# A change to a kernel

A Trainium2 kernel in raw Bass. Each change is traced through the code before it is run; then its result is given, and at the end why.

## The inputs

From the reference program:

~~~python
D_MODEL = 1024
BATCH = 1
SEQ = 256
DEPTH = 1
D_MIX = D_MODEL
HEAD_DIM = 64
SB_HEADS = 8
SB_WIDTH = SB_HEADS * HEAD_DIM
SG_HEADS = 8
SG_WIDTH = SG_HEADS * HEAD_DIM
D_IN = 3 * SB_WIDTH + 2 * SG_WIDTH
CHUNK = 128
Q_BLOCK = 128
N_GROUPS = 4
EXPERTS_PER_GROUP = 8
TOP_K = 2
D_EXPERT = 512
EPS = 1e-6
D_CONV = D_MODEL
CONV_A_WIDTH = 31
D_RNN = 1536
N_RNN_HEADS = 16
RNN_HEAD_DIM = D_RNN // N_RNN_HEADS
CONV_B_WIDTH = 4
LRU_C = 8.0
D_FF = 4 * D_MODEL
SPLITS = (D_CONV, D_CONV, D_RNN, D_RNN, D_MODEL, D_MODEL)
D_IN_2 = sum(SPLITS)
_drawn_inputs = setup_inputs
def setup_inputs(seed=0):
    out = dict(first_inputs(seed))
    for name, value in second_inputs(seed + 1).items():
        if name != "x":
            out[name + "_2"] = value
    return out
def setup_inputs(seed=0):
    import zlib
    import numpy as np
    out = dict(_drawn_inputs(seed))
    spreads = {}
    factors = {'sg_norm_g': 16.353,
     'b_spatial': 3.195,
     'sb_out_norm_g': 3.114,
     'sg_out_norm_g': 4.006,
     'b_router_group': 16.848,
     'b_router_expert': 22.877,
     'g_mix_2': 4.595,
     'conv_a_b_2': 14.82,
     'ln_g_2': 57.09,
     'ln_b_2': 54.663,
     'b_rg_a_2': 28.069,
     'b_rg_x_2': 51.592,
     'g_mlp_2': 10.375,
     'g_final_2': 23.217,
     'ffn_norm_g': 4.118,
     'b_in_2': 3.745,
     'conv_b_b_2': 3.859}
    for name, (base, spread) in spreads.items():
        noise = np.random.default_rng([zlib.crc32(name.encode()), seed]).standard_normal(out[name].shape)
        drawn = base * np.exp(spread * noise) if base else spread * noise
        out[name] = __import__('jax').numpy.asarray(drawn.astype(out[name].dtype))
    for name, factor in factors.items():
        out[name] = (out[name] * factor).astype(out[name].dtype)
    return out
~~~

## The kernel

This version passes the check below. Parts that the changes do not touch are left out, as marked.

~~~python
from contextlib import ExitStack
import numpy as np
import concourse.bass as bass
from concourse import mybir
F32 = mybir.dt.float32
F32R = mybir.dt.float32r
I32 = mybir.dt.int32
ALU = mybir.AluOpType
ACT = mybir.ActivationFunctionType
AX_X = mybir.AxisListType.X
P = 128
T = 256
TT = T // P
D = 1024
KC = D // P
EPS = 1e-6
HEADS, HEAD_DIM = 8, 64
# ... lines 18 to 26 left out
F_STRIP = D_EXPERT // STRIPS
D_STRIP = D // STRIPS
EXTRA_MAX = 2 * T // SLOTS - 1
BLOCK = 512
SLOT_FLOATS = KC * BLOCK
RING = 6
IN1_BLOCKS = 5
IN1_ORDER = [3, 4, 2, 0, 1]
IN1_HALVES, IN1_HI = 2 * IN1_BLOCKS, 3
VUG_HALVES = 6
PAIRS = HEADS // 2
OUT1_BLOCKS = 2
PRE = IN1_BLOCKS + OUT1_BLOCKS
D_RNN, RNN_HEAD = 1536, 96
RC = D_RNN // P
RG = 4
TAPS_A, TAPS_B = 31, 4
LRU_C = 8.0
D_FF = 4 * D
FC = D_FF // P
HALF = BLOCK // 2
HALF_FLOATS = KC * HALF
C_VA, C_GA, C_XB, C_GB, C_SA, C_SB, ZC = 0, 8, 16, 28, 40, 48, 56
IN2_ORDER = [4, 0] + list(range(8, 14)) + [5, 1, 6, 2, 7, 3] + list(range(14, 28))
IN2_HALVES = len(IN2_ORDER)
IN2_GROUP = 4
Z_BANKS = 4
B_SHORT, B_CONV, B_GA = 4, 6, 7
LRU_AFTER = 3
REST_LRU, REST_SCAN = (16, 17, 18), (22, 23, 24, 25)
RAW, HI = 4, 4
Z_GA, Z_XB, Z_GB, Z_SA, Z_SB = (c - C_GA for c in (C_GA, C_XB, C_GB, C_SA, C_SB))
# ... lines 59 to 65 stand in the diff
B_COMB, B_GATE, B_DOWN, B_TURN, B_GATHER = 0, 2, 4, 6, 7
V_BIN, V_CAB, V_LNG, V_LNB, V_CBB, V_BRA, V_BRX, V_LAM = 0, 56, 64, 72, 80, 92, 104, 116
def build(nc, A, out):
    ctx = ExitStack()
    with ctx:
        def sb(name, shape, dt=F32):
            return ctx.enter_context(nc.sbuf_tensor(name, shape, dt))
        def sem(name):
            return ctx.enter_context(nc.semaphore(name))
        ARENA = 17664
        mem = sb("mem", [P, RING * SLOT_FLOATS + ARENA])
        mem_at = nc.sbuf_base - 4 * (RING * SLOT_FLOATS + ARENA)
        slot = [mem[:, s * SLOT_FLOATS:(s + 1) * SLOT_FLOATS] for s in range(RING)]
        def carver(start, end):
            at = [start]
            def carve(*shape):
                n = int(np.prod(shape))
                view = mem[:, at[0]:at[0] + n]
                at[0] += n
                assert at[0] <= end, (at[0], end)
                if len(shape) == 2:
                    view = view.rearrange("p (a b) -> p a b", a=shape[0])
                if len(shape) == 3:
                    view = view.rearrange("p (a b c) -> p a b c", a=shape[0], b=shape[1])
                return view
            return carve
        a0 = RING * SLOT_FLOATS
        aend = a0 + ARENA
        X = sb("X", [P, TT, D])
        HN = sb("HN", [P, TT, KC, P])
        hn_at = nc.sbuf_base - 4 * TT * D
        HT = sb("HT", [P, KC, T])
        ht_at = nc.sbuf_base - 4 * TT * D
        ident = sb("ident", [P, P])
        mean_ones = sb("mean_ones", [P, P])
# ... lines 101 to 104 left out
        before = masks[:, 3, :]
# ... lines 106 to 127 left out
        PS = ctx.enter_context(nc.psum_tensor("PS", [P, 8, 512], F32))
# ... lines 129 to 155 left out
        Z = c(ZC - KC, T)
        UP = c(KC, PAD + T)
        CU = c(KC, T)
        VB, RB, AB = c(RC, T), c(RC, T), c(RC, T)
# ... lines 160 to 163 left out
        inv_ln = masks[:, 0:2, :].rearrange("p a b -> p (a b)")
        sb_place = Z[:, Z_SB:Z_SB + 6, :].rearrange("p a t -> p (a t)")
# ... lines 166 to 174 left out
        out1_hi = [parts(f"out1_hi{n}", mem_at + 4 * at, KC, HALF)
                   for n, at in enumerate((4 * SLOT_FLOATS, 4 * SLOT_FLOATS + HALF_FLOATS, a0 + D, a0 + D + HALF_FLOATS))]
        z_hi_part = [parts(f"z_hi{n}", mem_at + 4 * s * SLOT_FLOATS, 2, HALF_FLOATS) for n, s in enumerate((3, 0))]
        HT_hi = parts("HT_hi", hn_at, TT, KC, P)
        HT_rest = parts("HT_rest", ht_at, KC, T)
# ... lines 180 to 182 left out
        mlp_hi = [parts(f"mlp_hi{n}", mem_at + 4 * at, SLOT_FLOATS) for n, at in enumerate(mlp_hi_at)]
# ... lines 184 to 188 left out
        a_hi, a_rest = parts("a_hi", at_chunk(Z_GA), KC, T), parts("a_rest", at_cu, KC, T)
        m_hi, m_rest = parts("m_hi", at_chunk(Z_SB), KC, T), parts("m_rest", at_chunk(Z_SA), KC, T)
        wb_hi = [parts(f"wb_hi{n}", at, RC, HALF) for n, at in enumerate((at_vb, at_ab, at_chunk(Z_GB)))]
        wa_hi = [parts(f"wa_hi{n}", at, KC, HALF) for n, at in enumerate((at_up, at_ab, at_chunk(Z_GB + 4), at_vb))]
        wo_hi = [parts(f"wo_hi{n}", at, KC, HALF) for n, at in enumerate((at_chunk(Z_XB), at_chunk(Z_XB + KC), at_chunk(Z_GB + 4), at_chunk(Z_GA)))]
# ... lines 194 to 219 left out
        split_norms = ("attn", "mix", "mix2", "mlp2")
        hT_hi_ready, hT_rest_ready = sem("hT_hi_ready"), sem("hT_rest_ready")
# ... lines 222 to 230 left out
        norms = ["attn", "mix", "ffn", "mix2", "mlp2"]
# ... lines 232 to 259 left out
        sum_ready, v2_ready = sem("sum_ready"), sem("v2_ready")
# ... lines 261 to 263 left out
        mean_ps, centred, sq_ready, var_ps, scaled, a_ready = (
            sem("mean_ps"), sem("centred"), sem("sq_ready"), sem("var_ps"), sem("scaled"), sem("a_ready"))
        y_ps, m_ready = sem("y_ps"), sem("m_ready")
        o_ps, x3_ready = sem("o_ps"), sem("x3_ready")
        f_ps, f_bank_free, f_ready = sem("f_ps"), sem("f_bank_free"), sem("f_ready")
# ... lines 269 to 283 left out
        def gate_place(g, q):
            return PS[:, 3 * (g % 2) + q // 2, (q % 2) * T:(q % 2 + 1) * T]
# ... lines 286 to 290 left out
        def split_count(name, n):
            return 4 * split_norms.index(name) + n + 1
# ... lines 293 to 299 left out
        for half in range(2):
# ... lines 301 to 303 left out
        U_A, U_O = 4, 8
        def late_unit(u):
            load = u if u < U_A else L_A + (u - U_A) // 2
            raw, rest = slot[late_slot[load % 4]], ring_rest[late_slot[load % 4]][:, :]
            if u < U_A:
                views = [v[:, 0:RC * HALF].rearrange("p (k n) -> p k n", n=HALF) for v in (raw, rest)]
                return load, views[0], wb_hi[u % 3][:, :, :], views[1], (y_ps, 2) if u == 3 else None
            if u < U_O:
                hi, free = wa_hi[u - U_A], (None, (y_ps, 4), (y_ps, 6), (y_ps, KC))[u - U_A]
            else:
                hi, free = wo_hi[u - U_O], ((y_ps, KC), None, (y_ps, KC + 6), (y_ps, 2 * KC))[u - U_O]
            return load, half_block(raw, u), hi[:, :, :], half_block(rest, u), free
# ... lines 316 to 319 left out
        def late_used(n):
# ... lines 321 to 324 left out
            if n < L_F:
                return o_ps, 1 + max(WO_ORDER.index((tt, 2 * (n - L_O) + i)) for tt in range(TT) for i in range(2))
            half, b = (n - L_F) // 8, (n - L_F) % 8
            return (f_ps, 16 * half + 4 * (b + 1)) if b < 4 else (w2_used, 4 * half + b - 3)
# ... lines 329 to 338 left out
        def _(sp):
# ... lines 340 to 403 left out
            with sp.Fori(2, EXPERTS // 2) as pair:
                for i, where in enumerate((first, second)):
# ... lines 406 to 439 left out
            for n, src in enumerate(late):
# ... lines 441 to 447 left out
                dst = slot[late_slot[n % 4]][:, 0:rows_ * width].rearrange("p (k n) -> p k n", n=width)
                sp.dma_start(dst, src).then_inc(late_loaded[n % 4], 16)
            sp.wait_ge(fin_ready, 2)
            sp.dma_start(out_d[:, 0, :], fin[:, 0, :]).then_inc(stored, 16)
            for half in range(2):
                at = slice(half * BLOCK, (half + 1) * BLOCK)
# ... lines 454 to 457 left out
        def _(pool):
# ... lines 459 to 476 left out
            nc.gpsimd.memset(mean_ones[:, :], 1.0 / D).then_inc(consts, 1)
            link(nc.gpsimd.iota(iota_i[:, :], pattern=[[1, SLOTS]], base=0, channel_multiplier=0))
            nc.gpsimd.tensor_copy(iota_s[:, :], iota_i[:, :]).then_inc(consts, 1)
            for n in range(4):
                raw, rest = out1_half(n)
# ... lines 482 to 489 left out
                nc.gpsimd.tensor_tensor(rest, raw, out1_hi[n][:, :, :].bitcast(F32), ALU.subtract).then_inc(out1_rest_ready, 1)
# ... lines 491 to 499 left out
            for bd, w in ((BDA, A["w_rg_a_2"]), (BDX, A["w_rg_x_2"])):
                heads = w[0].rearrange("(g h) i j -> h i g j", g=RG)
                for h in range(4):
                    r0 = h * RNN_HEAD
                    while r0 < (h + 1) * RNN_HEAD:
                        chunk = r0 // P
                        r1 = min((chunk + 1) * P, (h + 1) * RNN_HEAD)
                        c0 = h * RNN_HEAD - chunk * RNN_HEAD
                        pool.dma_start(bd[r0 - chunk * P:r1 - chunk * P, :, chunk, c0:c0 + RNN_HEAD],
                                       heads[h, r0 - h * RNN_HEAD:r1 - h * RNN_HEAD]).then_inc(bd_loaded, 16)
                        r0 = r1
            pool.wait_ge(hT_rest_ready, split_count("mix2", 3))
# ... lines 512 to 520 left out
            for u in range(LATE_UNITS):
                if u == LATE_DVE:
                    continue
                _, raw, hi, rest, _ = late_unit(u)
                pool.wait_ge(late_hi_ready, u + 1)
                nc.gpsimd.tensor_tensor(rest, raw, hi.bitcast(F32), ALU.subtract).then_inc(late_rest_pool, 1)
# ... lines 527 to 533 left out
        def _(act):
# ... lines 535 to 549 left out
            def split_hT(name):
                for n in range(4):
                    tt, ks = n // 2, slice(4 * (n % 2), 4 * (n % 2) + 4)
                    act.wait_ge(hT_ready, hT_count(name, n))
                    nc.scalar.activation(HT_hi[:, tt, ks, :], HT[:, ks, tt * P:(tt + 1) * P], ACT.Copy).then_inc(hT_hi_ready, 1)
# ... lines 555 to 613 left out
            for half_n, rows_, ready in ((1, so, so_ready), (0, ao, ao_ready)):
                for tt in range(TT):
                    act.wait_ge(ready, tt + 1)
                    add_squares(rows_[:, tt, :], 4 + 2 * half_n + tt, square[:, 0:SB])
# ... lines 618 to 620 left out
            for dst, at in ((VEC, 0), (CAW, P), (CBW, P + TAPS_A * KC)):
                n = dst.shape[1]
                nc.scalar.activation(dst[:, :], PS[:, 0, at:at + n], ACT.Copy).then_inc(tables_ready, 1)
# ... lines 624 to 692 left out
            def take_z(n):
                for i in range(2):
                    ch = 2 * IN2_ORDER[n] + i
                    dst = UP[:, ch, PAD:] if ch < C_GA else Z[:, ch - C_GA, :]
                    if C_GA <= ch < C_XB:
                        dst = PS[:, B_GA, i * T:(i + 1) * T]
# ... lines 699 to 703 left out
                    nc.scalar.activation(dst, PS[:, (2 * n + i) % Z_BANKS, 0:T], func, bias=VEC[:, ch:ch + 1]).then_inc(z_bank_free, 1)
            def lru_sigmoids():
                for g in range(RG):
                    act.wait_ge(lru_ps, g + 1)
                    for k in range(3):
                        n = 3 * g + k
                        nc.scalar.activation(RB[:, n, :], gate_place(g, k), ACT.Sigmoid,
                                             bias=VEC[:, V_BRA + n:V_BRA + n + 1])
                        ins = nc.scalar.activation(IB[g][:, k, :], gate_place(g, 3 + k), ACT.Sigmoid,
# ... lines 713 to 716 left out
                for n in range(RC):
                    nc.scalar.activation(Z[:, Z_XB + n, :], RB[:, n, :], ACT.Tanh, scale=sp8[:, 2, n:n + 1])
# ... lines 719 to 723 left out
            def lru_roots():
                for g in range(RG):
                    act.wait_ge(lru_square, g + 1)
                    th = Z[:, Z_XB + 3 * g:Z_XB + 3 * g + 3, :]
                    nc.scalar.activation(th, th, ACT.Sqrt).then_inc(lru_root, 1)
            def split_h():
                for g in range(RG):
                    rows_ = slice(3 * g, 3 * g + 3)
                    act.wait_ge(h_ready, g + 1)
                    nc.scalar.activation(h_hi[:, rows_, :], RB[:, rows_, :], ACT.Copy).then_inc(out_hi_ready, 1)
            def split_late(u):
                load, raw, hi, _, free = late_unit(u)
# ... lines 736 to 738 left out
                nc.scalar.activation(hi, raw, ACT.Copy).then_inc(late_hi_ready, 1)
            for n in range(IN2_HALVES):
# ... lines 741 to 753 left out
                if n == ACT_CENTRED:
                    act.wait_ge(centred, 1)
                    nc.scalar.activation(Z[:, Z_GA:Z_GA + KC, :], CU, ACT.Square).then_inc(sq_ready, 1)
# ... lines 757 to 761 left out
            nc.scalar.activation(inv_ln, inv_ln, ACT.Sqrt).then_inc(var_root, 1)
            split_late(3)
            split_late(U_A)
            act.wait_ge(scaled, 1)
            for half in range(2):
                ks = slice(4 * half, 4 * half + 4)
                for k in range(4 * half, 4 * half + 4):
                    nc.scalar.activation(CU[:, k, :], CU[:, k, :], ACT.Silu, bias=VEC[:, V_LNB + k:V_LNB + k + 1],
                                         scale=VEC[:, V_LNG + k:V_LNG + k + 1]).then_inc(a_ready, 1)
                act.wait_ge(a_ready, 4 * half + 4)
                nc.scalar.activation(a_hi[:, ks, :], CU[:, ks, :], ACT.Copy).then_inc(out_hi_ready, 1)
            for u in range(U_A + 1, U_O + 2):
                split_late(u)
            def split_m(n):
                act.wait_ge(m_ready, n + 1)
                pair = slice(2 * n, 2 * n + 2)
                nc.scalar.activation(m_hi[:, pair, :], Z[:, Z_SA + 2 * n:Z_SA + 2 * n + 2, :], ACT.Copy).then_inc(out_hi_ready, 1)
            split_m(0)
            split_m(1)
            split_late(U_O + 2)
            split_m(2)
            split_m(3)
            split_late(U_O + 3)
            def split_mlp(n):
                act.wait_ge(*late_arrived(L_F + n))
                if n < 3:
                    act.wait_ge(y_ps, 2 * KC)
                elif n == 3:
                    act.wait_ge(o_ps, 8)
                else:
                    act.wait_ge(*late_used(L_F + n - 4))
                nc.scalar.activation(mlp_hi[n % 4][:, :], slot[late_slot[n % 4]], ACT.Copy).then_inc(mlp_hi_ready, 1)
            act.preload_act_table_set(SQRT_SET)
            split_mlp(0)
# ... lines 796 to 802 stand in the diff
            split_mlp(3)
            for half_n in range(2):
                for b in range(4):
                    at = 4 * half_n + b
# ... lines 807 to 815 stand in the diff
            act.preload_act_table_set(SQRT_SET)
            for tt in range(TT):
                act.wait_ge(x4_ready, 2 * tt + 1)
                link(nc.scalar.activation(fin[:, tt, 0:BLOCK], X[:, tt, 0:BLOCK], ACT.Square, accum_out=ss[:, 2 * tt:2 * tt + 1]))
                nc.scalar.activation(ss[:, 8 + tt:9 + tt], ss[:, 2 * tt:2 * tt + 1], ACT.Identity, scale=1.0 / D,
                                     bias=eps[:, :]).then_inc(half_squares, 1)
                act.wait_ge(x4_ready, 2 * tt + 2)
                link(nc.scalar.activation(fin[:, tt, BLOCK:D], X[:, tt, BLOCK:D], ACT.Square, accum_out=ss[:, 2 * tt + 1:2 * tt + 2]))
                act.wait_ge(half_squares, tt + 1)
                nc.scalar.activation(rstd[:, tt:tt + 1], ss[:, 2 * tt + 1:2 * tt + 2], ACT.Sqrt, scale=1.0 / D,
                                     bias=ss[:, 8 + tt:9 + tt]).then_inc(rms_ready["last"], 1)
        @block.vector
        def _(dve):
            done = [0]
            def link(ins):
                done[0] += 1
                ins.then_inc(dve_chain, 1)
                dve.wait_ge(dve_chain, done[0])
            def inverse_rms(name, col, n):
                dve.wait_ge(rms_ready[name], 1)
                link(nc.vector.reciprocal(rstd[:, col:col + n], rstd[:, col:col + n]))
            def permuted(tt):
                return HN[:, tt, :, :].rearrange("p k q -> p q k")
            def plain(v):
                return v.rearrange("p (q k) -> p q k", k=KC)
            def normalise(name, col):
                inverse_rms(name, col, TT)
                for tt in range(TT):
                    nc.vector.tensor_scalar(permuted(tt), plain(X[:, tt, :]), rstd[:, col + tt:col + tt + 1], None,
                                            ALU.mult).then_inc(rows[name], 1)
            def apply_gain(name, g, quarters=range(4)):
                if name == "attn":
# ... lines 848 to 852 left out
                for n in quarters:
                    tt, half = n // 2, n % 2
                    dve.wait_ge(turned, 4 * norms.index(name) + n + 1)
                    ks = slice(4 * half, 4 * half + 4)
# ... lines 857 to 859 left out
            def rest_hT(name, quarters=range(4)):
                for n in quarters:
                    tt, ks = n // 2, slice(4 * (n % 2), 4 * (n % 2) + 4)
                    dve.wait_ge(hT_hi_ready, split_count(name, n))
                    at = slice(tt * P, (tt + 1) * P)
                    nc.vector.tensor_tensor(HT_rest[:, ks, at], HT[:, ks, at], HT_hi[:, tt, ks, :].bitcast(F32),
                                            ALU.subtract).then_inc(hT_rest_ready, 1)
            def rest_in1(n):
                raw, rest = in1_half(n)
                dve.wait_ge(in1_hi_ready, n + 1)
                nc.vector.tensor_tensor(rest, raw, in1_hi[n % IN1_HI][:, :, :].bitcast(F32), ALU.subtract).then_inc(in1_rest_ready, 1)
# ... lines 871 to 934 left out
            for tt in range(TT):
                for half_n, src in enumerate((ao, so)):
                    nc.vector.tensor_scalar(permuted(tt)[:, 64 * half_n:64 * half_n + 64, :], plain(src[:, tt, :]),
                                            rstd[:, 4 + 2 * half_n + tt:5 + 2 * half_n + tt], None, ALU.mult).then_inc(rows["mix"], 1)
# ... lines 939 to 947 left out
            for n in range(4):
                dve.wait_ge(out1_ps, rows_done(n // 2, n % 2))
                half = slice((n // 2) * BLOCK, (n // 2 + 1) * BLOCK)
# ... lines 951 to 962 left out
            def first_max(values, n, top, onehot, tmp, places):
                link(nc.vector.tensor_reduce(top, values, AX_X, ALU.max))
                link(nc.vector.tensor_tensor(tmp, values, over(top, n), ALU.is_lt))
                link(nc.vector.scalar_tensor_tensor(tmp, tmp, 64.0, places, ALU.mult, ALU.add))
                link(nc.vector.tensor_reduce(place, tmp, AX_X, ALU.min))
# ... lines 968 to 978 left out
            link(nc.vector.tensor_reduce(e_sel, r_b.rearrange("p a (g e) -> p a e g", g=GROUPS), AX_X, ALU.add))
# ... lines 980 to 991 left out
            link(nc.vector.tensor_reduce(r_a[:, :, 6:7], r_a[:, :, 0:GROUPS], AX_X, ALU.add))
# ... lines 993 to 1016 left out
            select(iota_s[:, :], slice(0, PACK), PACK, None).then_inc(sel_ready, 1)
            def take_gathered(pack, slots=P):
                for r in range(2):
                    dve.wait_ge(gath_ps, 2 * pack + (r + 1))
                    ks = slice(4 * r, 4 * r + 4)
# ... lines 1022 to 1034 left out
            def add_pack(pack):
                for n in range(4):
                    half, tt = slice((n // 2) * BLOCK, (n // 2 + 1) * BLOCK), n % 2
# ... lines 1038 to 1051 left out
            def plan_extra_tiles():
# ... lines 1053 to 1057 left out
                link(nc.vector.tensor_reduce(last_row, over_row, AX_X, ALU.max))
# ... lines 1059 to 1071 left out
                for n, v in enumerate((rank, combine)):
# ... lines 1073 to 1077 left out
                for n, v in enumerate((rank, combine)):
# ... lines 1079 to 1081 left out
                for n, v in enumerate((rank, combine)):
# ... lines 1083 to 1095 left out
                link(nc.vector.tensor_reduce(extra_row[:, 1, :], extra_cmp[:, :, :], AX_X, ALU.add))
                link(nc.vector.tensor_tensor(extra_cmp[:, :, :], extra_cmp[:, :, :], sums.unsqueeze(1).broadcast_to((1, 16, EXPERTS)), ALU.mult))
                link(nc.vector.tensor_reduce(extra_row[:, 2, :], extra_cmp[:, :, :], AX_X, ALU.max))
# ... lines 1099 to 1190 left out
            def conv_a(pair):
# ... lines 1192 to 1194 left out
                chs = slice(2 * pair, 2 * pair + 2)
# ... lines 1196 to 1212 left out
            def short_conv(pair):
# ... lines 1214 to 1219 left out
                for step, k in enumerate((1, 2, 3, 0)):
                    for i in range(2):
# ... lines 1222 to 1225 left out
                        if step == 0:
                            ins = nc.vector.tensor_scalar(acc[:, i, 1:T], Z[:, Z_XB + n, 0:T - 1], CBW[:, tap:tap + 1],
                                                          VEC[:, V_CBB + n:V_CBB + n + 1], ALU.mult, ALU.add)
                        else:
                            to = VB[:, n, :] if k == 0 else acc[:, i, k:T]
                            ins = nc.vector.scalar_tensor_tensor(to, Z[:, Z_XB + n, 0:T - k], CBW[:, tap:tap + 1], acc[:, i, k:T],
# ... lines 1232 to 1241 left out
            for g in range(RG):
                rows_ = slice(3 * g, 3 * g + 3)
                dve.wait_ge(lru_gates, g + 1)
                nc.vector.tensor_tensor(VB[:, rows_, :], VB[:, rows_, :], IB[g], ALU.mult).then_inc(lru_input, 1)
            rest_half(REST_LRU[0])
            for g in range(RG):
                rows_ = slice(3 * g, 3 * g + 3)
                th = Z[:, Z_XB + 3 * g:Z_XB + 3 * g + 3, :]
                dve.wait_ge(lru_exp, g + 1)
                link(nc.vector.tensor_tensor(RB[:, rows_, :], AB[:, rows_, :], AB[:, rows_, :], ALU.mult))
                if g == 2:
                    rest_half(REST_LRU[1])
                nc.vector.scalar_tensor_tensor(th, RB[:, rows_, :], 1.0, th, ALU.add, ALU.mult).then_inc(lru_square, 1)
            rest_half(REST_LRU[2])
            conv_a(3)
            for i in range(2):
                dve.wait_ge(tap_step[i], TAPS_A * KC // 2)
            nc.vector.tensor_reduce(Z[:, Z_GA, :], CU.rearrange("p k t -> p t k"), AX_X, ALU.add).then_inc(sum_ready, 1)
            for g in range(RG):
                rows_ = slice(3 * g, 3 * g + 3)
                th = Z[:, Z_XB + 3 * g:Z_XB + 3 * g + 3, :]
                dve.wait_ge(lru_root, g + 1)
                link(nc.vector.memset(th[:, :, 0:1], 1.0))
                dve.wait_ge(lru_input, g + 1)
                link(nc.vector.tensor_tensor(VB[:, rows_, :], VB[:, rows_, :], th, ALU.mult))
                for n in range(3 * g, 3 * g + 3):
                    ins = nc.vector.tensor_tensor_scan(RB[:, n, :], AB[:, n, :], VB[:, n, :], 0.0, ALU.mult, ALU.add)
                link(ins)
                if g == 0:
                    dve.wait_ge(z_bank_free, Z_BANKS + 2 * (IN2_ORDER.index((C_GB + RC) // 2 - 1) + 1))
                nc.vector.tensor_tensor(RB[:, rows_, :], RB[:, rows_, :], Z[:, Z_GB + 3 * g:Z_GB + 3 * g + 3, :], ALU.mult).then_inc(h_ready, 1)
                rest_half(REST_SCAN[g])
            dve.wait_ge(mean_ps, 1)
            nc.vector.tensor_tensor(CU, CU, PS[:, 4, 0:T].unsqueeze(1).broadcast_to((P, KC, T)), ALU.subtract).then_inc(centred, 1)
            for g in range(RG):
# ... lines 1277 to 1287 stand in the diff
            link(nc.vector.reciprocal(inv_ln, inv_ln))
            nc.vector.tensor_tensor(CU, CU, inv_ln.unsqueeze(1).broadcast_to((P, KC, T)), ALU.mult).then_inc(scaled, 1)
            for half in range(2):
                ks = slice(4 * half, 4 * half + 4)
                dve.wait_ge(out_hi_ready, RG + half + 1)
                nc.vector.tensor_tensor(a_rest[:, ks, :], CU[:, ks, :], a_hi[:, ks, :].bitcast(F32), ALU.subtract).then_inc(out_rest_ready, 1)
            dve.wait_ge(z_bank_free, Z_BANKS + ZC)
            def bank_pair(n):
                return PS[:, n, :].rearrange("p (c t) -> p c t", c=2)
            def rest_m(n):
                dve.wait_ge(out_hi_ready, RG + 2 + n + 1)
                pair = slice(2 * n, 2 * n + 2)
                nc.vector.tensor_tensor(m_rest[:, pair, :], Z[:, Z_SA + 2 * n:Z_SA + 2 * n + 2, :], m_hi[:, pair, :].bitcast(F32),
                                        ALU.subtract).then_inc(out_rest_ready, 1)
            for n in range(KC // 2):
                dve.wait_ge(y_ps, 2 * n + 2)
                zb = Z[:, Z_SB + 2 * n:Z_SB + 2 * n + 2, :]
                link(nc.vector.tensor_tensor(zb, zb, bank_pair(n), ALU.mult))
            for n in range(KC // 2):
                dve.wait_ge(y_ps, KC + 2 * n + 2)
                za = Z[:, Z_SA + 2 * n:Z_SA + 2 * n + 2, :]
                link(nc.vector.tensor_tensor(za, za, bank_pair(4 + n), ALU.mult))
                nc.vector.tensor_tensor(za, za, Z[:, Z_SB + 2 * n:Z_SB + 2 * n + 2, :], ALU.add).then_inc(m_ready, 1)
                if n >= 1:
                    rest_m(n - 1)
            rest_m(KC // 2 - 1)
            def rest_mlp(n):
                dve.wait_ge(mlp_hi_ready, n + 1)
                nc.vector.tensor_tensor(ring_rest[late_slot[n % 4]][:, :], slot[late_slot[n % 4]], mlp_hi[n % 4][:, :].bitcast(F32),
                                        ALU.subtract).then_inc(mlp_rest_ready, 1)
            def add_out(tt, half):
                dve.wait_ge(o_ps, WO_ORDER.index((tt, 2 * half + 1)) + 1)
# ... lines 1320 to 1329 stand in the diff
            dve.wait_ge(hT_ready, hT_count("mlp2", 3))
            dve.sem_inc(f_bank_free, 4)
            rest_hT("mlp2", range(2, 4))
            rest_mlp(1)
            rest_mlp(2)
            inverse_rms("mlp2", 14, TT)
            r2 = rstd[:, 12:14]
            nc.vector.tensor_tensor(r2, rstd[:, 14:16], rstd[:, 14:16], ALU.mult).then_inc(r2_ready, 1)
            rest_mlp(3)
# ... lines 1339 to 1351 stand in the diff
            dve.wait_ge(r2_ready, 1)
            for tt in range(TT):
                for half in range(2):
                    dve.wait_ge(w2_last, 2 * tt + half + 1)
                    at = slice(half * BLOCK, (half + 1) * BLOCK)
                    nc.vector.scalar_tensor_tensor(X[:, tt, at], PS[:, 2 * half + tt, :], r2[:, tt:tt + 1], X[:, tt, at],
                                                   ALU.mult, ALU.add).then_inc(x4_ready, 1)
            for tt in range(TT):
                dve.wait_ge(rms_ready["last"], tt + 1)
                link(nc.vector.reciprocal(rstd[:, tt:tt + 1], rstd[:, tt:tt + 1]))
                for half in range(2):
                    at = slice(half * BLOCK, (half + 1) * BLOCK)
                    nc.vector.scalar_tensor_tensor(fin[:, tt, at], X[:, tt, at], rstd[:, tt:tt + 1], g_last[:, at],
                                                   ALU.mult, ALU.mult).then_inc(fin_ready, 1)
        @block.tensor
        def _(pe):
            def turn_rows(name):
                for n in range(4):
                    tt, half = n // 2, n % 2
                    if n % 2 == 0:
                        pe.wait_ge(rows[name], (tt + 1) * (2 if name == "mix" else 1))
                    for k in range(4):
                        ins = nc.tensor.transpose(PS[:, 4 + n, k * P:(k + 1) * P], HN[:, tt, 4 * half + k, :], ident[:, :])
                    ins.then_inc(turned, 1)
            def three_passes(dst, terms, start, stop):
                for n, (s_hi, s_rest, m_hi, m_rest) in enumerate(terms):
                    nc.tensor.matmul(dst, s_hi, m_hi, start=start and n == 0, stop=False, skip_group_check=True)
                    nc.tensor.matmul(dst, s_hi, m_rest, start=False, stop=False, skip_group_check=True)
                    ins = nc.tensor.matmul(dst, s_rest, m_hi, start=False, stop=stop and n == len(terms) - 1, skip_group_check=True)
                return ins
            def by_token_tile(v):
                return v.rearrange("p (a t) -> p a t", a=TT)
            def times_hT(dst, hi, rest, cols):
                return three_passes(by_token_tile(dst), [(hi[:, k, cols], rest[:, k, cols], HT_hi[:, :, k, :], by_token_tile(HT_rest[:, k, :]))
                                                         for k in range(KC)], True, True)
            def rows_times(tt, hi, rest):
                at = slice(tt * P, (tt + 1) * P)
                return [(HT_hi[:, tt, k, :], HT_rest[:, k, at], hi[:, k, :], rest[:, k, :]) for k in range(KC)]
            pe.wait_ge(consts, C_IDENT)
            turn_rows("attn")
            pe.wait_ge(hT_rest_ready, split_count("attn", 3))
# ... lines 1393 to 1399 left out
            for n in range(8):
# ... lines 1401 to 1404 left out
                times_hT(PS[:, n % 4, 0:T], in1_hi[half % IN1_HI][:, :, :], in1_half(half)[1],
                         slice((n % 2) * P, (n % 2 + 1) * P)).then_inc(qk_ps, 1)
            def scores(pair):
                if pair >= 2:
                    pe.wait_ge(att_x, pair - 1)
                for h in range(2):
                    k, q, ps = kT[:, pair, :], qT[:, 2 * pair + h, :], score_banks(pair)[:, h, :]
                    nc.tensor.matmul(ps[:, 0:T], k[:, 0:P], q, start=True, stop=False, skip_group_check=True)
                    ins = nc.tensor.matmul(ps[:, T:T + P], k[:, P:T], q[:, P:T], start=False, stop=False, skip_group_check=True)
                ins.then_inc(score_ps, 1)
            def later_keys(pair):
                pe.wait_ge(att_sp, pair + 1)
                for h in range(2):
                    t, ps = att_s[pair % 2][:, h, :], score_banks(pair)[:, h, :]
                    nc.tensor.matmul(ps[:, 0:T], tri_neg[:, :], t[:, 0:T], start=False, stop=False, skip_group_check=True)
                    nc.tensor.matmul(ps[:, P:T], neg_ones[:, :], t[:, T:T + P], start=False, stop=False, skip_group_check=True)
                    ins = nc.tensor.matmul(ps[:, T:T + P], tri_neg[:, :], t[:, T:T + P], start=False, stop=True, skip_group_check=True)
                ins.then_inc(att_ps, 1)
            def weighted_values(pair):
                pe.wait_ge(att_exp, pair + 1)
                for h in range(2):
                    a, cols = att_a[pair % 2][:, h, :], slice((2 * pair + h) * HEAD_DIM, (2 * pair + h + 1) * HEAD_DIM)
                    nc.tensor.matmul(PS[:, 2, cols], a[:, 0:P], V[:, 0, cols], start=True, stop=True)
                    nc.tensor.matmul(PS[:, 3, cols], a[:, P:T], V[:, 0, cols], start=True, stop=False)
                    ins = nc.tensor.matmul(PS[:, 3, cols], a[:, T:T + P], V[:, 1, cols], start=False, stop=True)
# ... lines 1430 to 1438 left out
            def spatial_mixing(tt):
                pe.wait_ge(wspT_ready, 3)
                pe.wait_ge(vg_ready, tt + 1)
                for h in range(HEADS):
                    cols = slice(h * HEAD_DIM, (h + 1) * HEAD_DIM)
                    ins = nc.tensor.matmul(PS[:, 4 + tt, cols], wspT[:, h, :], VG[:, tt, cols], start=True, stop=True)
# ... lines 1445 to 1469 left out
            pe.wait_ge(hT_rest_ready, split_count("mix", 3))
# ... lines 1471 to 1600 left out
                if i + 1 < PACK:
                    expert_gate_up(PACKS - 1, i + 1)
                expert_down(PACKS - 1, i)
            with pe.If(n_extra > 0):
                extra_gate_up(0)
            combine_pack(PACKS - 1, EXPERTS)
            with pe.If(n_extra > 0):
                extra_down(0)
            with pe.If(n_extra > 1):
                with pe.Fori(1, EXTRA_MAX) as j:
                    with pe.If(j < n_extra):
                        gather(j + PACKS)
                        extra_gate_up(j)
                        extra_down(j)
            turn_rows("mix2")
            pe.wait_ge(hT_rest_ready, split_count("mix2", 3))
            def z_round(r, after_lru):
                for h in range(IN2_GROUP):
                    pe.wait_ge(z_rest_ready, IN2_GROUP * r + (h + 1))
                    hi, rest = (v.rearrange("p (k n) -> p k n", n=HALF) for v in (z_hi(h), z_rest(h)))
                    for i in range(2):
                        if 2 * h + i == 3 and after_lru:
                            pe.wait_ge(lru_gates, RG)
                        pe.wait_ge(z_bank_free, 2 * IN2_GROUP * r + (2 * h + i + 1))
                        times_hT(PS[:, (2 * h + i) % Z_BANKS, 0:T], hi, rest, slice(i * P, (i + 1) * P)).then_inc(z_ps, 1)
            with pe.Fori(0, LRU_AFTER) as r:
                z_round(r, False)
            pe.wait_ge(bd_loaded, 16 * N_BD)
            pe.wait_ge(v2_ready, 1)
            for g in range(RG):
                if g < 2:
                    pe.wait_ge(z_bank_free, Z_BANKS + 2 * IN2_GROUP * LRU_AFTER - 1 + g)
# ... lines 1633 to 1645 stand in the diff
                z_round(r, True)
# ... lines 1647 to 1658 stand in the diff
                cols = slice((n % 2) * P, (n % 2 + 1) * P)
                ins = three_passes(PS[:, n // 2, (n % 2) * T:(n % 2 + 1) * T],
                                   [(hi[:, k, cols], rest[:, k, cols], h_hi[:, k, :], h_rest[:, k, :]) for k in range(RC)], True, True)
                ins.then_inc(y_ps, 1)
            for n in range(KC):
                if n % 2 == 0:
                    pe.wait_ge(*late_rest(U_A + n // 2))
                _, _, hi, rest, _ = late_unit(U_A + n // 2)
                cols = slice((n % 2) * P, (n % 2 + 1) * P)
                for k in range(KC):
                    if n == 0 and k % 4 == 0:
                        pe.wait_ge(out_rest_ready, k // 4 + 1)
                    ins = three_passes(PS[:, 4 + n // 2, (n % 2) * T:(n % 2 + 1) * T],
# ... lines 1672 to 1678 stand in the diff
                                                  X[:, tt, :].rearrange("p (q k) -> p k q", k=KC)[:, 4 * half + k, :], ident[:, :])
                    ins.then_inc(turned, 1)
            for step, (tt, n) in enumerate(WO_ORDER):
                if step == WO_TURN:
                    turn_x3(0)
                if tt == 0:
                    pe.wait_ge(*late_rest(U_O + n))
                _, _, hi, rest, _ = late_unit(U_O + n)
                at = slice(tt * P, (tt + 1) * P)
                for k in range(KC):
                    if step == 0 and k % 2 == 0:
                        pe.wait_ge(out_rest_ready, 2 + k // 2 + 1)
                    ins = three_passes(PS[:, n // 2 * 2 + tt, (n % 2) * HALF:(n % 2 + 1) * HALF],
                                       [(m_hi[:, k, at], m_rest[:, k, at], hi[:, k, :], rest[:, k, :])], k == 0, k == KC - 1)
                ins.then_inc(o_ps, 1)
            turn_x3(1)
            def w2_term(b, k, n, hi, rest, first):
# ... lines 1696 to 1709 stand in the diff
                    hi, rest = (v.rearrange("p (k n) -> p k n", n=D) for v in (mlp_hi[b][:, :], ring_rest[late_slot[b]][:, :]))
                    if half == 1 and b == 3:
                        for n in (0, 2, 1, 3):
                            for k in range(4):
                                ins = w2_term(b, k, n, hi, rest, False)
                            ins.then_inc(w2_last, 1)
                    else:
                        for k in range(4):
                            for n in range(4):
                                ins = w2_term(b, k, n, hi, rest, half == 0 and b == 0 and k == 0)
                        ins.then_inc(w2_used, 1)
_INS = [
    "x", "attn_norm_g", "w_in", "sg_norm_g", "w_spatial", "b_spatial", "sb_out_norm_g", "sg_out_norm_g", "w_out",
    "ffn_norm_g", "w_router_group", "b_router_group", "w_router_expert", "b_router_expert", "w_gate", "w_up",
    "w_down", "final_norm_g", "g_mix_2", "w_in_2", "b_in_2", "conv_a_w_2", "conv_a_b_2", "ln_g_2", "ln_b_2",
    "w_a_out_2", "conv_b_w_2", "conv_b_b_2", "w_rg_a_2", "b_rg_a_2", "w_rg_x_2", "b_rg_x_2", "lam_2", "w_b_out_2",
    "w_o_2", "g_mlp_2", "w_1_2", "w_2_2", "g_final_2",
]
def kernel(**inputs):
    import numpy as _np
    import concourse.bacc as _bacc
    from concourse import mybir as _mybir
    from concourse.bass_utils import run_bass_kernel_spmd as _run
    nc = _bacc.Bacc("TRN2", target_bir_lowering=False, num_devices=1)
    arrays, args = {}, {}
    for name in _INS:
        a = _np.ascontiguousarray(inputs[name])
        arrays[f"in_{name}"] = a
        args[name] = nc.dram_tensor(f"in_{name}", a.shape, _mybir.dt.from_np(a.dtype), kind="ExternalInput").ap()
    out = nc.dram_tensor("out", (1, T, D), _mybir.dt.float32, kind="ExternalOutput").ap()
    build(nc, args, out)
    r = _run(nc, [arrays], core_ids=[0])
    return r.results[0]["out"]
~~~

## The check

Each version is built for the chip and then run in the instruction-level simulator with its race detector on. The run must end, and the outputs must be finite and agree with the reference within bounds. A version can fail by a data race, a semaphore race, a deadlock, NaN or inf, wrong values, a read of memory that it has not written, or a refusal by the build. The simulator fills memory that was never written with NaN and refuses most reads of bytes that still belong to an earlier tile.

## Change 1, to the kernel above

~~~diff
--- before.py
+++ after.py
@@ -59,7 +59,7 @@
 PAD = TAPS_A - 1
 TAP_ROUND = 6
 ACT_ROOT, ACT_H = 17, 23
-WO_ORDER = ((0, 0), (0, 1), (0, 2), (1, 0), (0, 3), (1, 1), (1, 2), (1, 3))
+WO_ORDER = ((0, 0), (1, 0), (0, 1), (1, 1), (0, 2), (0, 3), (1, 2), (1, 3))
 WO_TURN = 6
 ACT_CENTRED = 25
 MASKED = -1e30
@@ -796,7 +796,7 @@
             split_mlp(1)
             split_hT("mlp2")
             for tt in range(TT):
-                act.wait_ge(x3_ready, 2 * tt + 2)
+                act.wait_ge(x3_ready, TT + tt + 1)
                 add_squares(X[:, tt, :], 14 + tt, UP.rearrange("p a t -> p (a t)")[:, 0:D])
             rms("mlp2", 14, TT, D)
             split_mlp(2)
@@ -807,9 +807,11 @@
                     for i in range(4):
                         act.wait_ge(f_ps, 4 * at + i + 1)
                         nc.scalar.activation(FT[:, 4 * b + i, :], PS[:, 4 + i, 0:T], ACT.Relu).then_inc(f_bank_free, 1)
-                    split_mlp(8 * half_n + b + 4)
+                        if i == 1 and b > 0:
+                            split_mlp(8 * half_n + b + 3)
                     act.wait_ge(f_squared, at + 1)
                     nc.scalar.activation(FT_hi[:, 4 * b:4 * b + 4, :], FT[:, 4 * b:4 * b + 4, :], ACT.Copy).then_inc(f_hi_ready, 1)
+                split_mlp(8 * half_n + 7)
                 if half_n == 0:
                     for b in range(4):
                         split_mlp(8 + b)
@@ -1277,11 +1279,11 @@
                 rows_ = slice(3 * g, 3 * g + 3)
                 dve.wait_ge(out_hi_ready, g + 1)
                 nc.vector.tensor_tensor(h_rest[:, rows_, :], RB[:, rows_, :], h_hi[:, rows_, :].bitcast(F32), ALU.subtract).then_inc(h_rest_ready, 1)
-            dve.wait_ge(sq_ready, 1)
-            nc.vector.tensor_reduce(inv_ln, Z[:, Z_GA:Z_GA + KC, :].rearrange("p k t -> p t k"), AX_X, ALU.add).then_inc(sum_ready, 1)
             _, raw, hi, rest, _ = late_unit(LATE_DVE)
             dve.wait_ge(late_hi_ready, LATE_DVE + 1)
             nc.vector.tensor_tensor(rest, raw, hi.bitcast(F32), ALU.subtract).then_inc(late_rest_dve, 1)
+            dve.wait_ge(sq_ready, 1)
+            nc.vector.tensor_reduce(inv_ln, Z[:, Z_GA:Z_GA + KC, :].rearrange("p k t -> p t k"), AX_X, ALU.add).then_inc(sum_ready, 1)
             dve.wait_ge(var_ps, 1)
             nc.vector.tensor_scalar(inv_ln, PS[:, 5, 0:T], EPS, None, ALU.add).then_inc(var_in, 1)
             dve.wait_ge(var_root, 1)
@@ -1320,10 +1322,10 @@
                 at = slice(half * BLOCK, (half + 1) * BLOCK)
                 nc.vector.tensor_tensor(X[:, tt, at], X[:, tt, at], PS[:, 2 * half + tt, :], ALU.add).then_inc(x3_ready, 1)
             add_out(0, 0)
+            add_out(1, 0)
             rest_mlp(0)
             add_out(0, 1)
             apply_gain("mlp2", G_MLP2, range(2))
-            add_out(1, 0)
             rest_hT("mlp2", range(2))
             add_out(1, 1)
             apply_gain("mlp2", G_MLP2, range(2, 4))
@@ -1339,13 +1341,15 @@
             for half_n in range(2):
                 for b in range(4):
                     at = 4 * half_n + b
+                    if b > 0:
+                        rest_mlp(8 * half_n + b + 3)
                     dve.wait_ge(f_bank_free, 4 * at + 8)
                     f4 = FT[:, 4 * b:4 * b + 4, :]
                     nc.vector.tensor_tensor(f4, f4, f4, ALU.mult).then_inc(f_squared, 1)
-                    rest_mlp(8 * half_n + b + 4)
                     dve.wait_ge(f_hi_ready, at + 1)
                     nc.vector.tensor_tensor(FT_rest[:, 4 * b:4 * b + 4, :], f4, FT_hi[:, 4 * b:4 * b + 4, :].bitcast(F32),
                                             ALU.subtract).then_inc(f_ready, 1)
+                rest_mlp(8 * half_n + 7)
                 if half_n == 0:
                     for b in range(4):
                         rest_mlp(8 + b)
@@ -1633,13 +1637,13 @@
                 if g >= 2:
                     pe.wait_ge(lru_gates, g - 1)
                 for bd, q in ((BDA, 0), (BDX, 3)):
-                    for o in range(3):
-                        dst = gate_place(g, q + o)
-                        pieces = [(o, 32 * o, 0, P)]
-                        pieces += [[(1, 0, 96, 32)], [(0, P, 0, 64), (2, 0, 64, 64)], [(1, 160, 0, 32)]][o]
-                        for n, (r, c0, p0, m) in enumerate(pieces):
-                            ins = nc.tensor.matmul(dst[p0:p0 + m], bd[:, g, r, c0:c0 + m], VB[:, 3 * g + r, :], start=n == 0,
-                                                   stop=n == len(pieces) - 1, skip_group_check=True)
+                    for outs, corners in (((0, 2), ((0, 1, 0, 96, 32), (2, 1, 160, 0, 32))), ((1,), ((1, 0, P, 0, 64), (1, 2, 0, 64, 64)))):
+                        for o in outs:
+                            nc.tensor.matmul(gate_place(g, q + o), bd[:, g, o, 32 * o:32 * o + P], VB[:, 3 * g + o, :], start=True,
+                                             stop=False, skip_group_check=True)
+                        for o, r, c0, p0, m in corners:
+                            ins = nc.tensor.matmul(gate_place(g, q + o)[p0:p0 + m], bd[:, g, r, c0:c0 + m], VB[:, 3 * g + r, :],
+                                                   start=False, stop=True, skip_group_check=True)
                 ins.then_inc(lru_ps, 1)
             pe.wait_ge(lru_gates, RG - 1)
             with pe.Fori(LRU_AFTER, IN2_HALVES // IN2_GROUP - 1) as r:
@@ -1647,12 +1651,13 @@
             pe.wait_ge(sum_ready, 1)
             nc.tensor.matmul(PS[:, 4, 0:T], mean_ones[:, :], Z[:, Z_GA, :], start=True, stop=True).then_inc(mean_ps, 1)
             z_round(IN2_HALVES // IN2_GROUP - 1, True)
-            pe.wait_ge(sum_ready, 2)
-            nc.tensor.matmul(PS[:, 5, 0:T], mean_ones[:, :], inv_ln, start=True, stop=True).then_inc(var_ps, 1)
             pe.wait_ge(z_bank_free, Z_BANKS + ZC)
             for n in range(KC):
                 if n == 0:
                     pe.wait_ge(h_rest_ready, RG)
+                if n == 2:
+                    pe.wait_ge(sum_ready, 2)
+                    nc.tensor.matmul(PS[:, 5, 0:T], mean_ones[:, :], inv_ln, start=True, stop=True).then_inc(var_ps, 1)
                 if n % 2 == 0:
                     pe.wait_ge(*late_rest(n // 2))
                 _, _, hi, rest, _ = late_unit(n // 2)
@@ -1672,7 +1677,7 @@
                                        [(hi[:, k, cols], rest[:, k, cols], a_hi[:, k, :], a_rest[:, k, :])], k == 0, k == KC - 1)
                 ins.then_inc(y_ps, 1)
             def turn_x3(tt):
-                pe.wait_ge(x3_ready, 2 * tt + 2)
+                pe.wait_ge(x3_ready, TT + tt + 1)
                 for half in range(2):
                     for k in range(4):
                         ins = nc.tensor.transpose(PS[:, 4 + 2 * tt + half, k * P:(k + 1) * P],
@@ -1696,14 +1701,26 @@
                 h, at = slice((n // 2) * BLOCK, (n // 2 + 1) * BLOCK), slice((n % 2) * P, (n % 2 + 1) * P)
                 return three_passes(PS[:, n, :], [(FT_hi[:, 4 * b + k, at], FT_rest[:, 4 * b + k, at], hi[:, k, h], rest[:, k, h])],
                                     first, False)
-            pe.wait_ge(hT_rest_ready, split_count("mlp2", 3))
+            def first_times_hT(dst, hi, rest, cols, name):
+                pe.wait_ge(hT_hi_ready, split_count(name, 3))
+                for k in range(KC):
+                    nc.tensor.matmul(by_token_tile(dst), hi[:, k, cols], HT_hi[:, :, k, :], start=k == 0, stop=False, skip_group_check=True)
+                    nc.tensor.matmul(by_token_tile(dst), rest[:, k, cols], HT_hi[:, :, k, :], start=False, stop=False, skip_group_check=True)
+                pe.wait_ge(hT_rest_ready, split_count(name, 3))
+                for k in range(KC):
+                    ins = nc.tensor.matmul(by_token_tile(dst), hi[:, k, cols], by_token_tile(HT_rest[:, k, :]), start=False,
+                                           stop=k == KC - 1, skip_group_check=True)
+                return ins
             for half in range(2):
                 for b in range(4):
                     pe.wait_ge(mlp_rest_ready, 8 * half + (b + 1))
                     hi, rest = (v.rearrange("p (k n) -> p k n", n=BLOCK) for v in (mlp_hi[b][:, :], ring_rest[late_slot[b]][:, :]))
                     for i in range(4):
                         pe.wait_ge(f_bank_free, 16 * half + (4 * b + i + 1))
-                        times_hT(PS[:, 4 + i, 0:T], hi, rest, slice(i * P, (i + 1) * P)).then_inc(f_ps, 1)
+                        if (half, b, i) == (0, 0, 0):
+                            first_times_hT(PS[:, 4, 0:T], hi, rest, slice(0, P), "mlp2").then_inc(f_ps, 1)
+                        else:
+                            times_hT(PS[:, 4 + i, 0:T], hi, rest, slice(i * P, (i + 1) * P)).then_inc(f_ps, 1)
                 for b in range(4):
                     pe.wait_ge(mlp_rest_ready, 8 * half + (b + 5))
                     pe.wait_ge(f_ready, 4 * half + (b + 1))
~~~

### Trace

1. Diff hunks in order.
 - H1: `WO_ORDER` becomes (0,0),(1,0),(0,1),(1,1),(0,2),(0,3),(1,2),(1,3). It drives `o_ps` counts, banks 0-3, `late_used` and `add_out`.
 - H2: ACT waits for `x3_ready` at 3 and 4 instead of 2 and 4.
 - H3: ACT `split_mlp` calls move (`mlp_hi`, `mlp_hi_ready`).
 - H4: DVE runs the `LATE_DVE` subtraction before the `sq_ready` reduction.
 - H5: DVE `add_out(1, 0)` moves up.
 - H6: DVE `rest_mlp` calls move.
 - H7: PE gate matmuls are regrouped, banks 0-5.
 - H8: PE variance matmul (bank 5, `sum_ready` 2, `var_ps`) moves into the y loop at n == 2.
 - H9: `turn_x3` waits for 3 and 4.
 - H10: `first_times_hT` splits the first MLP product; the leading `hT_rest_ready` wait moves inside it.

2. H1, H5, banks. Destination is `PS[:, n // 2 * 2 + tt, ...]`. Steps 0..7 write banks 0,1,0,1,2,2,3,3. Each group of 8 k terms ends before the other half of its bank opens with start, so clearing the bank's written bits hits only a finished sum, whose data stays (the Trainium skill's PSUM page). `add_out(0,0)` waits for index(0,1)+1 = 3, `add_out(1,0)` for 4, `add_out(0,1)` for 6, `add_out(1,1)` for 8. After count 3 PE writes banks 1, 2, 3, never bank 0; after 4 it writes 2 and 3; after 6 it writes 3 and the transpose banks 4, 5. No reader shares a bank with a writer.

3. H1 weights. `if tt == 0: pe.wait_ge(*late_rest(U_O + n))`: is tt 0 always first for its n? Order per n: n=0 steps 0,1; n=1 steps 2,3; n=2 steps 4,6; n=3 steps 5,7. It is. The incremental `out_rest_ready` wait at step 0 ends at 2+3+1 = 6, so `m_rest` is whole before step 1. `late_used(L_O)` becomes 1+max(0,1,2,3) = 4, and units U_O and U_O+1 are last read at step 3. `late_used` of the next load gives 8. Both are computed from the tuple.

4. H2, H9. DVE increments `x3_ready` in the order (0,0),(1,0),(0,1),(1,1). Token tile 0 is whole at 3, tile 1 at 4; `TT + tt + 1` gives 3 and 4. Can `turn_x3(0)` at step 6 deadlock? It needs `add_out(0,1)`, which needs `o_ps` 6 (steps 0-5 issued before) and the preceding `rest_mlp(0)`, hence `split_mlp(0)`. That ACT call waits for `y_ps` 2*KC, already reached, and for its load, whose slot was last held by an A-weight load. The SP wait line is left out, but the place of this load relative to the A product does not change. `turn_x3(0)` writes banks 4, 5, last read through `bank_pair(4 + n)` by linked DVE operations before `m_ready`; the `x3_ready` increments come later on DVE. Then `turned` feeds gain quarters 0,1, `split_hT` feeds `rest_hT` 0,1, and PE has meanwhile gone on to steps 6, 7, so `o_ps` 8 arrives. No cycle.

5. H3, H6, counts. ACT order in half 0: b=1 splits 4, b=2 splits 5, b=3 splits 6, then 7, then 8..11; half 1: 12, 13, 14, 15. DVE rest order is 4,5,6,7,8..11,12..15. Both are monotone, so `mlp_hi_ready` n+1 names the right unit.
 - First trip: at b=1, i=1 ACT has seen `f_ps` 6; `split_mlp(4)` needs `f_ps` 4. PE reached 6 with `f_bank_free` 4+4 from the b=0 Relus and `mlp_rest_ready` 2.
 - DVE at b=0 has no rest call: it waits for `f_bank_free` 8, squares, and gets `f_hi_ready` 1. At b=1 it waits for `mlp_hi_ready` 5, which ACT gives without needing `f_squared` 2. It then waits for 12, and ACT supplies Relus 2, 3.
 - Half 1, b=1: `split_mlp(12)` needs `f_ps` 20; ACT has passed 22.
 - End of a half: `split_mlp(7)` needs `f_ps` 16, met. `split_mlp(8)` needs `w2_used` 1; PE needs `mlp_rest_ready` 5 and `f_ready` 1, both given before. For its b=3 it needs 8 and `f_ready` 4; DVE gives `f_ready` 4 before `rest_mlp(7)`, and ACT does not block between. The last unit 15 gives 16, the last PE wait.
 The `ring_rest` overwrite by `rest_mlp(n)` follows the ACT use wait through `mlp_hi_ready`.

6. H7, pieces. Old o=0: main plus (1,0,96,32); o=1: main plus (0,P,0,64),(2,0,64,64); o=2: main plus (1,160,0,32). New corner tuples give the same r, c0, p0, m. Could a start clear an open group? For g even: q=0 in bank 0 and q=2 in bank 1 open together; both close; q=1 then starts in bank 0. Then q=3 in bank 1 and q=5 in bank 2 open; both close; q=4 starts in bank 2. Open pairs never share a bank. g odd shifts all by 3. Both o=1 corners carry stop=True, but they cover disjoint partitions 0-63 and 64-127, and the stop flag has no effect on hardware. `ins` is the last matmul issued; PE matmuls complete in order, so `lru_ps` is sound. All three banks are freed before the group by the unchanged waits: `z_bank_free` 27 for g=0 leaves only bank 3 pending.

7. H8. Could y products 0 and 1 depend on the variance? They need `late_rest(0)`, thus ACT `split_late(0)`. In the passing code DVE waited for `late_hi_ready` LATE_DVE+1 ≥ 1 before producing `var_in`, and this split must precede the ACT root, or that code would hang. `h_rest_ready` RG also comes before the reduction on DVE. `split_late(3)` waits for `y_ps` 2, which PE produces before its n==2 wait. Bank 5 is not a y bank (0-3); the A product first enters banks 4, 5 after `out_rest_ready` 1, which follows `scaled`, which follows the DVE read of bank 5. `inv_ln` is rewritten only after `var_ps`.

8. H4. Does the earlier subtraction close a cycle? It needs the hi copy of unit LATE_DVE. Unit 3 is impossible by step 7's argument, and units 0-2 have `free` None, so the split does not wait for `sum_ready` 2. `z_round` of the last round no longer precedes a sum wait either. The ACT placement and the address of `ring_rest` are left out; the printed write is to the ring remainder, not to `Z_GA` or `inv_ln`, and `late_hi_ready` still precedes it. Whether the dropped `sq_ready` order protected an older z remainder cannot be read from printed lines.

9. H10. The sum is k over hi·hi and rest·hi, then hi·rest: the same three products, start only at the first, stop at the last, in bank 4. Is bank 4 free? `f_bank_free` 1 comes from `dve.sem_inc(f_bank_free, 4)` after `hT_ready` quarter 3, so the gain reads are complete. `HT_hi` is guarded by 4*3+4 = 16, all four quarters. `HT_rest`, which shares HT's bytes, is read only after `hT_rest_ready` 16. Later products follow on the same queue. DVE reaches `rest_hT` 2,3 without needing `f_ps`. Shapes repeat `times_hT`: [P, TT, P] moving, P stationary columns.

10. Weighing. Every changed count matches its producer, and PSUM groups stay separate. The riskiest new access is the early bank 4 and `HT_hi` use, closed by the `f_bank_free` increment and `hT_hi_ready` 16; the remaining doubt is the moved `LATE_DVE` write, whose older guards are unprinted. The forecast is that the version passes.

Verdict before the run: it passes the check (chance of passing: 86 in 100).

### Result

The version passed the check. It also gave the right result on a Trainium2 chip.

## Why change 1 passed

A near version failed with a data race:

~~~text
RaceCondition: Single-core race (core 0)
WRITE(X) without proper synchronization with prior op READ(X) which is PE instruction #4693, but this WRITE is only synchronized with PE instructions through #4692.
Prior Instruction I-6545 :  PE Matmult wait:S[x3_ready]>=2 out=[dt.float32@PS_set+2048:[[4096, 128], [1, 128]]] in=[dt.float32@ident_set:[[128, 128], [1, 128]], dt.float32@X_set:[[2048, 128], [8, 128]]] start_tensor_calc=True stop_tensor_calc=True is_transpose=True tile_size=(128, 128) tile_position=(0, 0) 
[cut]
~~~

From that version to this one:

~~~diff
--- before.py
+++ after.py
@@ -797,5 +797,5 @@
             split_hT("mlp2")
             for tt in range(TT):
-                act.wait_ge(x3_ready, 2 * tt + 2)
+                act.wait_ge(x3_ready, TT + tt + 1)
                 add_squares(X[:, tt, :], 14 + tt, UP.rearrange("p a t -> p (a t)")[:, 0:D])
             rms("mlp2", 14, TT, D)
@@ -1678,5 +1678,5 @@
                 ins.then_inc(y_ps, 1)
             def turn_x3(tt):
-                pe.wait_ge(x3_ready, 2 * tt + 2)
+                pe.wait_ge(x3_ready, TT + tt + 1)
                 for half in range(2):
                     for k in range(4):
~~~

The place most easily broken is the meaning of `x3_ready`. DVE now runs `add_out(0, 0)`, `add_out(1, 0)`, `add_out(0, 1)`, `add_out(1, 1)`, each adding one, so token tile 0 is whole at 3 and tile 1 at 4. `pe.wait_ge(x3_ready, TT + tt + 1)` waits for exactly 3 and 4.

The near version kept `2 * tt + 2`, which is 2 for tile 0. The message shows that wait, `x3_ready>=2`, on a transpose from `X_set` to `PS_set+2048`: bank 4, so tile 0, half 0, k 0. Its step of 8 over 128 elements spans both halves of the row, so it reads columns that `add_out(0, 1)` still has to write. The message does not name the writer; it is likely that add. It waits only for `o_ps` 6, counted by steps 0 to 5, and `turn_x3(0)` is issued after those. That fits a write synchronized only through the PE instruction just before the transpose.

The ACT wait was wrong in the same way but covered: `split_hT("mlp2")` before it needs all four `hT_ready` quarters, and the last two follow `add_out(1, 1)`. The rule comes from the code: a count names the producer's n-th increment, whichever tile that is.

The trace in hindsight. The forecast was right. Step 4 decided it: it lists the new increment order and gets tile 0 whole at 3 and tile 1 at 4; the near version had 2 in place of the 3, and already had the 4. Its recount of `o_ps` 6 for `add_out(0,1)` in step 2 also holds. One remark in step 8 is false: the last `z_round` still comes before the `sum_ready` 2 wait in PE order, since that wait only moved to n == 2 of the y loop. It is harmless, because the moved `LATE_DVE` subtraction needs no `sum_ready` 2. Step 10 ranks bank 4 and `HT_hi` as the riskiest access, while the near run broke at the `X` read that step 4 had already closed. Steps 4, 7 and 8 rest partly on left-out lines: the SP load wait, the place of the early `split_late` calls, and the address behind the `LATE_DVE` write. The passing run settles step 8's open doubt for the simulator's race detector; on the chip only a right result is known.

To carry over. When the order of operations that increment one shared semaphore changes, list the new increments one by one and recompute every wait that takes a count to mean a particular tile is whole, checking which columns a strided reader spans.
